# A change to a kernel

A Trainium2 kernel in raw Bass. Each change is traced through the code before it is run; then its result is given, and at the end why.

## The inputs

From the reference program:

~~~python
D_MODEL = 1024
BATCH = 1
SEQ = 256
DEPTH = 1
N_MIXERS = 2
N_ATTN_LAYERS = (DEPTH + N_MIXERS - 1) // N_MIXERS
N_FOURIER_LAYERS = DEPTH // N_MIXERS
N_DIFF_HEADS = 8
DIFF_HEAD_DIM = D_MODEL // N_DIFF_HEADS // 2
DIFF_V_DIM = 2 * DIFF_HEAD_DIM
Q_BLOCK = 128
N_FOURIER_GROUPS = 4
FOURIER_GROUP_DIM = D_MODEL // N_FOURIER_GROUPS
N_EXPERT_GROUPS = 4
EXPERTS_PER_GROUP = 4
N_EXPERTS = N_EXPERT_GROUPS * EXPERTS_PER_GROUP
EXPERT_TOP_K = 2
D_EXPERT = D_MODEL // 2
N_ADA = 6
ADA_INIT_SCALE = 0.5
EPS = 1e-6
N_ATTN_HEADS = 8
ATTN_HEAD_DIM = 64
KV_LATENT = 256
N_IDX_HEADS = 8
IDX_HEAD_DIM = 32
TOPK_MAX = 256
N_RWKV_HEADS = 8
RWKV_HEAD_DIM = 64
DECAY_LORA = 64
AAA_LORA = 64
GATE_LORA = 160
N_GROUPS = 4
EXPERTS_PER_GROUP_2 = 8
N_EXPERTS_2 = N_GROUPS * EXPERTS_PER_GROUP_2
D_EXPERT_2 = 512
TOP_K_EXPERTS = 2
NORM_EPS = 1e-6
GN_EPS = 64e-5
ATTN_W = N_ATTN_HEADS * ATTN_HEAD_DIM
RWKV_W = N_RWKV_HEADS * RWKV_HEAD_DIM
IDX_Q_W = N_IDX_HEADS * IDX_HEAD_DIM
def setup_inputs(seed=0):
    out = dict(first_inputs(seed))
    for name, value in second_inputs(seed + 1).items():
        if name != "x":
            out[name + "_2"] = value
    return out
def setup_inputs(seed=0):
    import zlib
    import numpy as np
    out = dict(_drawn_inputs(seed))
    spreads = {}
    factors = {'norm_mix': 6.666,
     'norm_ffn': 4.158,
     'attn_lam_q1': 3.155,
     'attn_lam_k1': 102.712,
     'attn_lam_q2': 6.639,
     'attn_lam_k2': 8.0,
     'attn_subln': 4.716,
     'router_group_b': 8.0,
     'router_expert_b': 7.964,
     'mix_norm_g_2': 4.313,
     'kv_norm_g_2': 28.621,
     'q_norm_g_2': 30.375,
     'k_norm_g_2': 32.938,
     'rwkv_w2_2': 5.41,
     'rwkv_a0_2': 7.459,
     'rwkv_k_k_2': 200.0,
     'rwkv_k_a_2': 8.0,
     'rwkv_ln_w_2': 200.0,
     'rwkv_ln_b_2': 197.439,
     'moe_norm_g_2': 14.388,
     'router_expert_bias_2': 32.474,
     'rwkv_w0_2': 2.686}
    for name, (base, spread) in spreads.items():
        noise = np.random.default_rng([zlib.crc32(name.encode()), seed]).standard_normal(out[name].shape)
        drawn = base * np.exp(spread * noise) if base else spread * noise
        out[name] = __import__('jax').numpy.asarray(drawn.astype(out[name].dtype))
    for name, factor in factors.items():
        out[name] = (out[name] * factor).astype(out[name].dtype)
    return out
~~~

## The kernel

This version passes the check below. Parts that the changes do not touch are left out, as marked.

~~~python
import math
from contextlib import ExitStack
import numpy as np
import concourse.bass as bass
from concourse import mybir
F32 = mybir.dt.float32
I32 = mybir.dt.int32
ALU = mybir.AluOpType
ACT = mybir.ActivationFunctionType
X = mybir.AxisListType.X
P = 128
S = 256
D = 1024
NT = S // P
KC = D // P
EPS = 1e-6
CELL = 4096
# ... lines 18 to 32 left out
def build(nc, inp, out, debug=None, until=99):
    ctx = ExitStack()
    with ctx:
# ... lines 36 to 38 left out
        def sem(name):
            if name not in sems:
                sems[name] = nc.alloc_semaphore(name)
            return sems[name]
# ... lines 43 to 59 left out
        v_step = chain(nc.vector, "v_chain")
# ... lines 61 to 64 left out
        tmp = sb("tmp", CELL)
        x_sb = sb("x_sb", NT * D)
        xn_sb = sb("xn_sb", NT * D)
        hT_sb = sb("hT_sb", KC * S)
        gate_rows = sb("gate_rows", 2 * D)
        ident = sb("ident", P)
        ones = sb("ones", P)
        before = sb("before", P)
# ... lines 73 to 78 left out
        modc = sb("modc", 4 * KC)
        small = sb("small", 64)
# ... lines 81 to 89 left out
        ps = [ctx.enter_context(nc.psum_tensor(f"ps{i}", [P, 512], F32)) for i in range(8)]
        x3 = x_sb[:, :].rearrange("p (t d) -> p t d", t=NT)
        xn3 = xn_sb[:, :].rearrange("p (t d) -> p t d", t=NT)
        hT = hT_sb[:, :].rearrange("p (c s) -> p c s", c=KC)
        g_b = gate_rows[:, :].rearrange("p (g d) -> p g d", g=2)
# ... lines 95 to 102 left out
        rowsA = tmp[:, 0:P]
        rowsC = tmp[0:16, 2 * P:3 * P]
# ... lines 105 to 108 left out
        PERM_COLS = ["norm_ffn", "ada_b_3", "ada_b_4", "moe_norm_g_2", "ada_b_2_3", "ada_b_2_4"]
        def colP(name):
            i = PERM_COLS.index(name)
            return colsP[:, i * KC:(i + 1) * KC]
        def load_perm(sp):
            vectors = (inp["norm_ffn"][0], inp["ada_b"][0, 3 * D:4 * D], inp["ada_b"][0, 4 * D:5 * D],
                       inp["moe_norm_g_2"][0], inp["ada_b_2"][0, 3 * D:4 * D], inp["ada_b_2"][0, 4 * D:5 * D])
# ... lines 116 to 119 left out
        lam = small[:, 0:8]
        N_ADA_P = 24
        FIRST_ADA = 8
        FIRST_COLS = 1
        def ada_source(w, m, kk):
            return w[2 * kk * P:(2 * kk + 2) * P, m * D:(m + 1) * D].rearrange("(k p) n -> p k n", p=P)
# ... lines 126 to 136 left out
        def load_ada(sp, pieces_):
            for i in pieces_:
                if ada_earlier(i):
                    sp.wait_ge(sem(f"ada_used{ada_turn(i)}"), ada_earlier(i))
                if i < FIRST_ADA:
                    sp.dma_start(first_slot(i), inp["ada_w"][0][i * P:(i + 1) * P, 0:2 * D]).then_inc(sem(f"ada_loaded{i}"), 16)
# ... lines 143 to 147 left out
        def ada_op(v, i, h):
            m, k = i // 4, 2 * (i % 4) + h
            a = acc[:, m * D:(m + 1) * D]
# ... lines 151 to 166 left out
        def load_ada2(sp, k):
# ... lines 168 to 170 left out
            sp.dma_start(ada2_at(k), inp["ada_w_2"][0][k * P:(k + 1) * P, 2 * D:6 * D]).then_inc(sem(f"ada2_loaded{k % 2}"), 16)
        def ada2_ready(eng, k):
            eng.wait_ge(sem(f"ada2_loaded{k % 2}"), 16 * (k // 2 + 1))
        def sum_ada2_cols(v, k):
            ada2_ready(v, k)
            w, s = ada2_at(k)[:, D:3 * D], cond[:, KC + k:KC + k + 1]
            if k == 0:
                ins = v.tensor_scalar(xn_sb[:, :], w, s, None, ALU.mult)
            else:
                v.wait_ge(sem("ada2_cols_summed"), k)
                ins = v.scalar_tensor_tensor(xn_sb[:, :], w, s, xn_sb[:, :], ALU.mult, ALU.add)
            ins.then_inc(sem("ada2_cols_summed"), 1)
        def sum_ada2_rows(v, k):
            ada2_ready(v, k)
            w, s = ada2_at(k).rearrange("p (m n) -> p m n", m=4)[:, 0:4:3, :], cond[:, KC + k:KC + k + 1]
            if k == 0:
                ins = v.tensor_scalar(g_b, w, s, None, ALU.mult)
            else:
                v.wait_ge(sem("ada2_rows_summed"), k)
                ins = v.scalar_tensor_tensor(g_b, w, s, g_b, ALU.mult, ALU.add)
            ins.then_inc(sem("ada2_rows_summed"), 1)
        def load_gate_bias(sp, i, dst):
            m = (2, 5)[i]
            sp.dma_start(dst, inp["ada_b_2"][0:1, m * D:(m + 1) * D]).then_inc(sem(f"g2_bias{i}"), 16)
        def gate_row2(pe, i, bank, bias):
            n = i % 2 * 512
            pe.wait_ge(sem(f"g2_bias{i // 2}"), 16)
            pe.matmul(bank[:, :], ones[:, :], g_b[:, i // 2, n:n + 512], start=True, stop=False)
            pe.matmul(bank[:, :], ones[0:1, :], bias[0:1, n:n + 512], start=False, stop=True).then_inc(sem("g2_psum"), 1)
        def gate_out2(act, i, bank):
            act.wait_ge(sem("g2_psum"), i + 1)
            act.activation(g_b[:, i // 2, i % 2 * 512:(i % 2 + 1) * 512], bank[:, :], ACT.Copy).then_inc(sem("g2_out"), 1)
        def mod_columns2(pe, n):
            vec = xn_sb[:, n * D:(n + 1) * D].rearrange("p (q c) -> p c q", c=KC)
            for c in range(KC):
                last = pe.matmul(ps[0][:, c:c + 1], vec[:, c, :], ones[:, 0:1], start=True, stop=True)
            last.then_inc(sem("modc2_psum"), 1)
        def ada_wait(eng, n):
            last = {}
            for i in range(n):
# ... lines 211 to 223 stand in the diff
            i = 4 * m + 3
            eng.wait_ge(sem(f"ada_used{ada_turn(i)}"), ada_earlier(i) + 1)
# ... lines 226 to 231 left out
        def ada_rows(pe, m, bank0, name):
            for n in range(2):
                last = pe.matmul(ps[bank0 + n][:, :], ones[:, :], acc[:, m * D + n * 512:m * D + (n + 1) * 512],
                                 start=True, stop=True)
            last.then_inc(sem(name), 1)
# ... lines 237 to 274 stand in the diff
            o = (c % 2) * S
            return hT[:, c, :], ps[4 + c // 2][:, o:o + S], modc[:, m + c:m + c + 1], modc[:, m + KC + c:m + KC + c + 1]
        HT_VECTOR, HT_SCALAR = (0, 1, 4, 5), (2, 3, 6, 7)
        def hT_vector(v, n):
            for c in HT_VECTOR:
                v.wait_ge(sem("hT_psum"), 4 * n + c // 2 + 1)
                dst, src, scale, shift = hT_args(n, c)
                v.tensor_scalar(dst, src, scale, shift, ALU.mult, ALU.add).then_inc(sem("hT_done_v"), 1)
        def hT_scalar(act, n):
            act.wait_ge(sem("modc_ready"), (1, 2, 3, 4)[n])
            for c in HT_SCALAR:
                act.wait_ge(sem("hT_psum"), 4 * n + c // 2 + 1)
# ... lines 287 to 289 left out
            eng.wait_ge(sem("hT_done_v"), 4 * n + len([x for x in HT_VECTOR if x <= c]))
# ... lines 291 to 295 left out
        def router_w(ne):
            w = router_width(ne)
            return tmp[:, 2048:2048 + KC * w].rearrange("p (c n) -> p c n", c=KC)
        part_logits = tmp[:, 3072:3072 + S]
        def router_pick(pool, ne):
            w = router_width(ne)
            p_step(pool.tensor_copy(unused[:, 0:4 + ne], ident[:, 0:4 + ne]))
            for j in range(1, P // w):
                ins = pool.tensor_tensor(unused[:, 0:4 + ne], unused[:, 0:4 + ne], ident[:, j * w:j * w + 4 + ne], ALU.add)
# ... lines 305 to 339 left out
        def start_sync(sp):
# ... lines 341 to 344 left out
            sp.dma_start(x3, inp["x"][0].rearrange("(t p) d -> p t d", p=P)).then_inc(sem("x_loaded"), 16)
# ... lines 346 to 371 left out
        def start_pool(pool):
            p_step(pool.memset(ident[:, :], 0.0))
            pool.affine_select(out=ident[:, :], in_=ident[:, :], compare_op=ALU.not_equal, fill=1.0, base=0,
                               pattern=[[-1, P]], channel_multiplier=1).then_inc(sem("ident"), 1)
# ... lines 376 to 380 left out
            p_step(pool.affine_select(out=before[:, :], in_=ones[:, :], compare_op=ALU.is_gt, fill=0.0, base=0,
# ... lines 382 to 386 left out
        def start_tensor(pe):
            pe.wait_ge(sem("ident"), 1)
            pe.wait_ge(sem("c_loaded"), 32)
            pe.transpose(ps[2][:, 0:16], rowsC, ident[0:16, 0:16]).then_inc(sem("c_psum"), 1)
# ... lines 391 to 397 stand in the diff
            pe.transpose(ps[0][:, 0:P], rowsA, ident[:, :]).then_inc(sem("colsA_psum"), 1)
            for k in range(6, 8):
                sum_first(pe, k)
            pe.wait_ge(sem("rows_0"), 1)
            for c in range(4):
                last = pe.transpose(ps[3][:, c * P:(c + 1) * P], rows_0[:, c * P:(c + 1) * P], ident[:, :])
            last.then_inc(sem("modc_psum"), 1)
        def start_scalar(act):
            act.wait_ge(sem("c_psum"), 1)
            act.activation(cond[:, :], ps[2][:, 0:16], ACT.Sigmoid).then_inc(sem("sig_c"), 1)
            rms_scalar(act, 0, xn_sb, ("x_loaded", 16, 16))
            act.wait_ge(sem("ada_used7"), 1)
            act.activation(rows_0, ps[1][:, :], ACT.Copy).then_inc(sem("rows_0"), 1)
# ... lines 411 to 417 stand in the diff
        U = H * NT
        qkT = tmp[:, :].rearrange("p (w h s) -> p w h s", w=2, h=H)
        v3 = xn3
# ... lines 421 to 423 left out
        aT = acc[:, 1536:2048].rearrange("p (b n) -> p b n", b=2)
        o_heads = side[:, 6144:8192]
# ... lines 426 to 432 stand in the diff
                return a.rearrange("p (j c) -> p j c", j=2) if len(ps_shift.shape) == 3 else a
            shift, scale = modc[:, vec_shift:vec_shift + KC], modc[:, vec_scale:vec_scale + KC]
            v_step(v.tensor_tensor(shaped(shift), ps_shift, shaped(ada_shift), ALU.add))
            v_step(v.tensor_tensor(shaped(scale), ps_scale, shaped(ada_scale), ALU.add))
            v.scalar_tensor_tensor(scale, scale, 1.0, norm_col, ALU.add, ALU.mult).then_inc(sem("modc_ready"), 1)
            v.wait_ge(sem("modc_ready"), count)
        def per_head(at, hs):
            return st_a[:, at:at + U].rearrange("p (t h) -> p t h", t=NT)[:, :, hs]
        def head_root(act, n, hs):
            act.wait_ge(sem("o_ms"), n + 1)
            act.activation(per_head(208, hs), per_head(224, hs), ACT.Sqrt).then_inc(sem("o_root"), 1)
        def norm_heads(v, n, hs):
            v.wait_ge(sem("o_sq"), U if n else U - 2)
            v.tensor_scalar(per_head(224, hs), per_head(128, hs), 1.0 / P, EPS, ALU.mult, ALU.add).then_inc(sem("o_ms"), 1)
            v.wait_ge(sem("o_root"), n + 1)
            v_step(v.reciprocal(per_head(240, hs), per_head(208, hs)))
# ... lines 449 to 453 left out
        def gate_add(v, i, bank0):
            v.wait_ge(sem("gb_loaded"), 32)
            v.wait_ge(sem("g_psum"), i + 1)
            for n in range(2):
                a = g_b[:, i, n * 512:(n + 1) * 512]
                ins = v.tensor_tensor(a, ps[bank0 + n][:, :], a, ALU.add)
            ins.then_inc(sem("g_out"), 1)
        if True:
            def attention_sync(sp):
# ... lines 463 to 469 left out
                for i, m in enumerate((2, 5)):
                    sp.dma_start(g_b[:, i, :], inp["ada_b"][0:1, m * D:(m + 1) * D].broadcast_to((P, D))).then_inc(
                        sem("gb_loaded"), 16)
                load_ada(sp, range(12, 24))
                sp.wait_ge(sem("v_psum"), H // 2)
                sp.dma_start(cell(4), w_cols(inp["attn_w_out"][0], 0, 512)).then_inc(sem("wo1_loaded0"), 16)
                load_expert(sp, 0, (0, 2))
                sp.wait_ge(sem("v_psum"), H)
# ... lines 478 to 484 left out
            def attention_tensor(pe):
# ... lines 486 to 508 left out
                def scores(u):
# ... lines 510 to 512 left out
                    if u >= 2:
                        pe.wait_ge(sem("att_biased"), u - 1)
# ... lines 515 to 518 left out
                def turn(u):
# ... lines 520 to 522 left out
                    for k in range(2):
                        last = pe.transpose(ps[4][:, k * P:(k + 1) * P], sS[:, u % 3, k * P:(k + 1) * P], ident[:, :])
# ... lines 525 to 536 left out
                def rows_b():
                    pe.wait_ge(sem("rowsB_loaded"), 16 * N_ROWS_B)
                    pe.transpose(ps[5][:, 0:P], rowsB, ident[:, :]).then_inc(sem("colsB_psum"), 1)
                for h in range(H):
                    a, b = 2 * h - 2, 2 * h - 1
                    if h < H:
# ... lines 543 to 545 left out
                    if h < H:
# ... lines 547 to 564 left out
                scores(U - 2)
                scores(U - 1)
                vec_ready(pe, 2)
# ... lines 568 to 574 stand in the diff
            def attention_scalar(act):
                hT_scalar(act, 0)
# ... lines 577 to 585 left out
                def square(u):
                    h, t = u // NT, u % NT
                    act.wait_ge(sem("att_o"), u + 1)
                    if u:
                        act.wait_ge(sem("o_sq"), u)
                    act.activation(unused[:, :], o3[:, t, h * P:(h + 1) * P], ACT.Square,
                                   accum_out=st_a[:, 128 + t * H + h:129 + t * H + h]).then_inc(sem("o_sq"), 1)
                for h in range(H + 1):
# ... lines 594 to 600 left out
                    if h == H:
                        load_sqrt(act, 0)
                    if h >= 2:
                        square(a - 2)
                        square(b - 2)
                    if h == H:
                        head_root(act, 0, slice(0, H - 1))
                    if h < H:
# ... lines 609 to 614 left out
                    if h < H:
# ... lines 616 to 618 left out
                square(U - 2)
                square(U - 1)
                head_root(act, 1, slice(H - 1, H))
            def attention_vector(v):
                v.wait_ge(sem("modc_psum"), FIRST_COLS)
                turned = ps[3][:, :].rearrange("p (c j r) -> p j c r", c=4, j=4)[:, :, :, 0]
                fill_modc(v, 1, 0, KC, turned[:, 0:2, :], turned[:, 2:4, :],
# ... lines 626 to 645 left out
                def first(u):
# ... lines 647 to 653 left out
                    ins.then_inc(sem("att_biased"), 1)
                    v.wait_ge(sem("att_biased"), u + 1)
# ... lines 656 to 659 left out
                def second(u):
# ... lines 661 to 663 left out
                    v_step(v.reciprocal(r, st_a[:, 4 * u + 2:4 * u + 4]))
# ... lines 665 to 672 left out
                for h in range(H + 1):
                    a, b = 2 * h - 2, 2 * h - 1
                    todo = [(i, k) for i in range(ada_at[h], ada_at[h + 1]) for k in range(2)]
                    def fill(n):
                        for _ in range(min(n, len(todo))):
                            ada_op(v, *todo.pop(0))
                    if h == 0:
# ... lines 680 to 686 stand in the diff
                        second(a)
                        second(b)
                        if h == H:
                            gate_add(v, 0, 6)
                            norm_heads(v, 0, slice(0, H - 1))
                        fill(2)
                        third(a)
                        fill(2)
                        third(b)
                    fill(2 * 3)
# ... lines 697 to 699 left out
        def load_router(sp, k, wg, we, bg, be):
# ... lines 701 to 705 left out
            if bg is not None:
                sp.dma_start(tmp[:, 2560:2560 + NG], bg.broadcast_to((P, NG))).then_inc(sem(f"router{k}"), 16)
            sp.dma_start(tmp[:, 2560 + NG:2560 + NG + ne], be.broadcast_to((P, ne))).then_inc(sem(f"router{k}"), 16)
        oT = hT
        def residual(v, g, i, name):
            t, n = g // 2, g % 2
            v.wait_ge(sem(name), g + 1)
            y = tmp[:, g * 512:(g + 1) * 512]
            v_step(v.tensor_tensor(y, ps[g][:, :], g_b[:, i, n * 512:(n + 1) * 512], ALU.mult))
            xs = x3[:, t, n * 512:(n + 1) * 512]
            v.tensor_tensor(xs, xs, y, ALU.add).then_inc(sem(name + "_x"), 1)
# ... lines 717 to 719 left out
        def output_sync(sp):
            load_router(sp, 0, inp["router_group_w"][0], inp["router_expert_w"][0].rearrange("d g e -> d (g e)"),
                        inp["router_group_b"], inp["router_expert_b"].rearrange("a g e -> a (g e)"))
            sp.wait_ge(sem("y1"), 4)
            load_expert(sp, 0, (4, 5))
        def output_pool(pool):
            pool.wait_ge(sem("att_scores"), U)
            clear_router(pool, 0, 16)
            pool.wait_ge(sem("o_sq"), U)
            router_pick(pool, 16)
        def output_tensor(pe):
            pe.wait_ge(sem("g_out"), 1)
            for n, step in enumerate(OT_STEPS):
                if n == 0:
                    pe.wait_ge(sem("o_normed"), 1)
                if step == (0, 1):
                    pe.wait_ge(sem("att_o"), U)
# ... lines 737 to 739 left out
                for c in step:
                    for t in range(NT):
                        o = (c % 2) * S + t * P
                        last = pe.transpose(ps[4 + c // 2][:, o:o + P], o3[:, t, c * P:(c + 1) * P], ident[:, :])
                last.then_inc(sem("oT_psum"), 1)
# ... lines 745 to 750 stand in the diff
                    if g == 0:
                        done = [x for x in OT_ORDER[:i + 1] if (x in OT_SCALAR) == (c in OT_SCALAR)]
                        pe.wait_ge(sem("oT_done_a" if c in OT_SCALAR else "oT_done_v"), len(done))
# ... lines 754 to 763 stand in the diff
            pe.wait_ge(sem("y1_x"), 4)
            ada_rows(pe, 5, 2, "g_psum")
        def output_scalar(act):
            for step in OT_STEPS:
                if step[0] in OT_SCALAR:
                    act.wait_ge(sem("oT_psum"), OT_STEPS.index(step) + 1)
# ... lines 770 to 776 stand in the diff
            norm_heads(v, 1, slice(H - 1, H))
            for step in OT_STEPS:
                if step[0] not in OT_SCALAR:
                    v.wait_ge(sem("oT_psum"), OT_STEPS.index(step) + 1)
# ... lines 781 to 792 stand in the diff
        Q_TAB = QROUNDS * NE_MAX + 4
        QUAD_TABLES = [acc[:, i * NT * Q_TAB:(i + 1) * NT * Q_TAB].rearrange("p (t n) -> p t n", t=NT) for i in range(3)]
# ... lines 795 to 809 left out
        def spare(e):
            return acc[:, 2048 + e * 2048:4096 + e * 2048] if e < 2 else tmp[:, 1792:3840]
# ... lines 812 to 814 left out
        def quad_slots(v, out_, tab, col):
            pos = QUAD_TABLES[0]
            for e in range(4):
                es = slice(e * QSLOTS, (e + 1) * QSLOTS)
                for t in range(NT):
                    p1, m1 = [a[:, t, col + e:col + e + 1] if isinstance(col, int) else a[:, t, bass.ds(col + e, 1)]
                              for a in (pos, tab)]
                    last = v.tensor_scalar(out_[:, t, es], slot_ids[:, 0:QSLOTS], p1, m1, ALU.is_equal, ALU.mult)
            return last
        quad_oh = tmp[:, 1024:1280].rearrange("p (t n) -> p t n", t=NT)
        def route(k, ne, has_bg):
# ... lines 826 to 828 left out
            bias = tmp[:, 2560:2560 + NR]
# ... lines 830 to 833 left out
            def t2(*dims):
                n = int(np.prod(dims))
                a = tmp[:, at[0]:at[0] + n]
# ... lines 837 to 851 left out
            if True:
                def route_pool(pool):
                    pool.iota(prio, pattern=[[-1, 8]], base=8, channel_multiplier=0,
                              allow_small_or_imprecise_dtypes=True).then_inc(sem("prio"), 1)
                    pool.memset(acc[:, 0:2 * D], 0.0)
# ... lines 857 to 869 left out
                def route_vector(v):
# ... lines 871 to 899 left out
                    v_step(v.reciprocal(gw, zs))
                    v.wait_ge(sem("d12_exp"), k + 1)
                    v_step(v.tensor_scalar(w1, d12, 1.0, None, ALU.add))
                    v_step(v.reciprocal(w1, w1))
# ... lines 904 to 934 left out
        def experts_quads(afterwards):
# ... lines 936 to 1065 left out
            def quads_scalar(act):
# ... lines 1067 to 1081 left out
                for h in range(2):
                    act.wait_ge(sem("q_y_done"), 2 * h + 2)
                    act.activation(x3[:, 1, h * 512:(h + 1) * 512], y_ps[2 + h][:, :], ACT.Copy).then_inc(sem("x_last1"), 1)
            def quads_vector(v):
                v.wait_ge(sem("g2_out"), 4)
                rounds = count_rounds(v)
                with v.Fori(0, rounds * NQ) as it:
# ... lines 1089 to 1100 left out
                    v.tensor_tensor(outb[:, 0:512], out_ps[0][:, :], g_b[:, 1, 0:512], ALU.mult).then_inc(sem("q_out0_done"), 1)
                    v.wait_ge(sem("q_used"), 6 * it + 6)
                    v.tensor_tensor(outb[:, 512:1024], out_ps[1][:, :], g_b[:, 1, 512:1024], ALU.mult).then_inc(
                        sem("q_out1_done"), 1)
                for h in range(2):
                    v.wait_ge(sem("q_y_done"), 2 * h + 1)
                    v.tensor_copy(x3[:, 0, h * 512:(h + 1) * 512], y_ps[h][:, :]).then_inc(sem("x_last0"), 1)
            return quads_sync, quads_tensor, quads_scalar, quads_vector
        def route_quads():
# ... lines 1110 to 1133 left out
            if True:
# ... lines 1135 to 1158 left out
                def route_vector(v):
# ... lines 1160 to 1215 left out
                    quad_slots(v, tmp[:, 1280:1536].rearrange("p (t n) -> p t n", t=NT), gate, 0).then_inc(sem("q_oh_done"), 1)
            return route_pool, route_tensor, route_scalar, route_vector
        def experts(k, ne, sides=None, afterwards=None, ahead=True):
# ... lines 1219 to 1263 left out
            with nc.Block() as block:
# ... lines 1265 to 1384 left out
                def _(v):
# ... lines 1386 to 1431 left out
                    for g in range(5):
                        if g < 4:
                            t, h = g // 2, g % 2
                            v.wait_ge(sem("y_done" + n), t + 1)
                            v.tensor_tensor(y_of(g), y_ps[g][:, :], g_b[:, 1, h * 512:(h + 1) * 512], ALU.mult).then_inc(
# ... lines 1437 to 1442 left out
        def ada2_side(eng, it):
            ws, a = acc[:, 2 * D:4 * D], acc[:, 0:2 * D]
            if eng is nc.sync:
                if not isinstance(it, int) or it:
                    eng.wait_ge(sem("ada2_row_used"), it)
                eng.dma_start(ws, inp["ada_w_2"][0][bass.ds(it * P, P), 0:2 * D]).then_inc(sem("ada2_row_loaded"), 16)
# ... lines 1449 to 1452 left out
        def after_first(sp, last_pair):
            sp.dma_start(g_b[:, 0, :], inp["norm_final"].rearrange("(a n) -> a n", a=1).broadcast_to((P, D))).then_inc(
# ... lines 1455 to 1582 left out
        def head_norm(v, sq, st, act_sem, who, a):
            v.wait_ge(sem(act_sem), at(who + "_sq"))
            v_step(v.tensor_reduce(st6[:, st:st + 16], sq.rearrange("p (g d) -> p g d", d=64), X, ALU.add))
            v.tensor_scalar(st6[:, st:st + 16], st6[:, st:st + 16], 1.0 / 64, EPS, ALU.mult, ALU.add).then_inc(sem("norm_vec"), 1)
            v.wait_ge(sem(act_sem), at(who + "_root"))
            v_step(v.reciprocal(st6[:, st:st + 16], st6[:, st + 16:st + 32]))
            g = a.rearrange("p (g d) -> p g d", d=64)
            v.tensor_tensor(g, g, st6[:, st:st + 16].unsqueeze(2).broadcast_to((P, 16, 64)), ALU.mult).then_inc(sem("norm_vec"), 1)
        q_tok = tmp[:, 0:1024].rearrange("p (t d) -> p t d", t=NT)
        kvl = tmp[:, 1024:1536].rearrange("p (t d) -> p t d", t=NT)
        qiT = tmp[:, 1536:2048].rearrange("p (c s) -> p c s", c=2)
        kiT = tmp[:, 2048:2304]
        wi_w = tmp[:, 3008:3072].rearrange("p (c n) -> p c n", c=KC)
        krep = tmp[:, 3072:4096].rearrange("p (c n) -> p c n", c=KC)
        w_idx = small[:, 24:40]
        omm = small[:, 40:55]
# ... lines 1599 to 1605 left out
        if True:
# ... lines 1607 to 1630 left out
            def project_pool(pool):
                pool.memset(mixed[:, 14, :], 0.0).then_inc(sem("mixed_zero"), 1)
                pool.wait_ge(sem("mixed_zero"), 1)
                for m in (M_STRICT, M_INCL, M_16, M_OFF, M_16L, chunk_of):
                    p_step(pool.memset(m, 0.0 if m is M_OFF else 1.0))
                def block_mask(m, size, upper, strict):
                    v3_ = m.rearrange("p (b n) -> p b n", n=size)
                    s_ = 1 if upper else -1
                    p_step(pool.affine_select(out=v3_, in_=v3_, compare_op=ALU.is_gt if strict else ALU.is_ge, fill=0.0,
                                              base=0, pattern=[[s_ * size, P // size], [s_, size]], channel_multiplier=-s_))
                    p_step(pool.affine_select(out=v3_, in_=v3_, compare_op=ALU.is_ge, fill=0.0, base=0,
                                              pattern=[[-size, P // size], [0, size]], channel_multiplier=1))
                    p_step(pool.affine_select(out=v3_, in_=v3_, compare_op=ALU.is_gt, fill=0.0, base=size,
# ... lines 1644 to 1649 left out
                p_step(pool.affine_select(out=chunk_of, in_=chunk_of, compare_op=ALU.is_ge, fill=0.0, base=0,
                                          pattern=[[-32, 4]], channel_multiplier=1))
                p_step(pool.affine_select(out=chunk_of, in_=chunk_of, compare_op=ALU.is_gt, fill=0.0, base=32,
                                          pattern=[[32, 4]], channel_multiplier=-1))
# ... lines 1654 to 1661 stand in the diff
                        p2_ready(pe, 0)
                    for c in range(KC):
# ... lines 1664 to 1692 left out
                    shifted_product(pe, m)
                for m in range(4, SHIFT_NOW):
# ... lines 1695 to 1701 stand in the diff
                    act.activation(q_tok[:, t, :], ps[t][:, :], ACT.Copy).then_inc(sem("pj_out"), 1)
                act.wait_ge(sem("pj_psum"), at("pj_kv", 1))
                act.activation(tmp[:, 1024:1536], ps[2][:, :], ACT.Copy).then_inc(sem("pj_out"), 1)
                act.wait_ge(sem("pj_out"), at("pj_q_out", 2))
                act.activation(acc[:, 4096:5120], tmp[:, 0:1024], ACT.Square).then_inc(sem("pj_out"), 1)
# ... lines 1707 to 1711 left out
                act.activation(st6[:, 4:6], st6[:, 2:4], ACT.Sqrt).then_inc(sem("pj_out"), 1)
                act.wait_ge(sem("norm_vec"), at("q_ms", 1))
                act.activation(st6[:, 32:48], st6[:, 16:32], ACT.Sqrt).then_inc(sem("pj_out"), 1)
                act.wait_ge(sem("pj_psum"), at("pj_qi", 1))
                act.activation(tmp[:, 1536:2048], ps[3][:, :], ACT.Copy).then_inc(sem("pj_out"), 1)
# ... lines 1717 to 1724 left out
                    shifted_own(act, m)
                for m in range(4, SHIFT_NOW):
# ... lines 1727 to 1736 stand in the diff
                for k in range(4):
                    sum_ada2_rows(v, k)
                    sum_ada2_cols(v, k)
                v.wait_ge(sem("pj_out"), at("lat_sq", 2))
                v.tensor_scalar(st6[:, 2:4], st6[:, 0:2], 1.0 / S, EPS, ALU.mult, ALU.add).then_inc(sem("norm_vec"), 1)
                v.wait_ge(sem("pj_out"), at("lat_root", 1))
                v_step(v.reciprocal(st6[:, 6:8], st6[:, 4:6]))
                v.tensor_tensor(kvl, kvl, st6[:, 6:8].unsqueeze(2).broadcast_to((P, NT, S)), ALU.mult).then_inc(sem("norm_vec"), 1)
                head_norm(v, acc[:, 4096:5120], 16, "pj_out", "q", tmp[:, 0:1024])
# ... lines 1746 to 1773 left out
        if True:
# ... lines 1775 to 1781 left out
            def sparse_pool(pool):
# ... lines 1783 to 1786 left out
                for t in range(NT):
                    pool.wait_ge(sem("idx_score"), t + 1)
                    pool.affine_select(out=work[:, t, :], in_=work[:, t, :], compare_op=ALU.is_ge, fill=-BIG, base=t * P,
                                       pattern=[[-1, S]], channel_multiplier=1).then_inc(sem("idx_causal"), 1)
                for t in range(NT):
                    ins = pool.affine_select(out=dst2[:, t, :], in_=dst2[:, t, :], compare_op=ALU.is_ge, fill=1.0e32, base=t * P,
                                             pattern=[[-1, S]], channel_multiplier=1)
                ins.then_inc(sem("dst2"), 1)
            def sparse_tensor(pe):
                pe.wait_ge(sem("idx_relu"), 16)
                pe.wait_ge(sem("norm_vec"), at("lat_normed", 1))
                for c in range(2):
                    for t in range(NT):
                        last = pe.transpose(ps[2][:, c * S + t * P:c * S + (t + 1) * P], kvl[:, t, c * P:(c + 1) * P], ident[:, :])
                last.then_inc(sem("turn_psum"), 1)
                pe.wait_ge(sem("norm_vec"), at("q_normed", 1))
                for c in range(4):
                    for t in range(NT):
                        last = pe.transpose(ps[c // 2][:, (c % 2) * S + t * P:(c % 2) * S + (t + 1) * P],
                                            q_tok[:, t, c * P:(c + 1) * P], ident[:, :])
# ... lines 1807 to 1821 left out
                for c in range(4):
                    for t in range(NT):
                        last = pe.transpose(ps[c // 2][:, (c % 2) * S + t * P:(c % 2) * S + (t + 1) * P],
                                            k_tok[:, t, c * P:(c + 1) * P], ident[:, :])
# ... lines 1826 to 1836 left out
                def turn(u):
# ... lines 1838 to 1842 left out
                    for k in range(2):
                        last = pe.transpose(ps[4 + u % 2][:, k * P:(k + 1) * P], ee[:, u % 2, k * P:(k + 1) * P], ident[:, :])
# ... lines 1845 to 1877 left out
            def sparse_scalar(act):
# ... lines 1879 to 1889 left out
                act.activation(st6[:, 64:80], st6[:, 48:64], ACT.Sqrt).then_inc(sem("k_act"), 1)
# ... lines 1891 to 2145 left out
        if True:
# ... lines 2147 to 2162 left out
            def recur_pool(pool):
                pool.wait_ge(sem("prep_act"), at("tok_out", 3))
                cm = chunk_of.unsqueeze(2).broadcast_to((P, 4, 64))
                for u in range(16):
# ... lines 2167 to 2172 left out
                    pool.memset(small[:, 60:61], 0.0).then_inc(sem("i_spread"), 1)
                    pool.wait_ge(sem("i_spread"), u + 1)
            def recur_tensor(pe):
# ... lines 2176 to 2200 left out
                def steps(u):
# ... lines 2202 to 2239 left out
                    def turned():
                        pe.wait_ge(sem("i_gh"), 2 * u + 1)
                        pe.matmul(ps[B][js, 0:P], mat(b, UH)[:, 64:P], ident[:, :], start=True, stop=True).then_inc(sem("i_sol"), 1)
# ... lines 2243 to 2306 left out
            def recur_vector(v):
                def steps(u):
                    h, t, js, q, b = inst(u)
                    B = 4 * b
                    def first():
# ... lines 2312 to 2314 left out
                        v.tensor_tensor(mat(b, PTA), mat(b, QTA), ident[:, :], ALU.add).then_inc(sem(f"i_q{b}"), 1)
# ... lines 2316 to 2337 left out
                    def maps():
                        v.wait_ge(sem("i_maps"), u + 1)
                        v.tensor_tensor(MT[js, q, 4 * t:4 * t + 4, :], ps[B + 2][js, 0:S].rearrange("p (c d) -> p c d", c=4),
                                        ident[js, js].unsqueeze(1).broadcast_to((64, 4, 64)), ALU.add).then_inc(sem("i_mdone"), 1)
# ... lines 2342 to 2353 left out
        if True:
# ... lines 2355 to 2359 left out
            def scan_tensor(pe):
# ... lines 2361 to 2408 left out
                for t in range(NT):
# ... lines 2410 to 2413 left out
                    for c in range(4):
                        last = pe.transpose(ps[6 + c // 2][:, (c % 2) * S + t * P:(c % 2) * S + (t + 1) * P],
                                            y_flat[:, t, c * P:(c + 1) * P], ident[:, :])
# ... lines 2417 to 2419 left out
            def scan_scalar(act):
                load_sqrt(act, 3)
                for t in range(NT):
# ... lines 2423 to 2425 left out
                    act.activation(st7[:, 8 * t:8 * t + 8], st7[:, 8 * t:8 * t + 8], ACT.Sqrt).then_inc(sem("y_root"), 1)
                for i in range(2):
                    gate_out2(act, i, ps[i])
            def scan_vector(v):
# ... lines 2430 to 2470 left out
                def divide(t):
# ... lines 2472 to 2476 left out
                    v_step(v.reciprocal(m, m))
# ... lines 2478 to 2493 left out
                v.wait_ge(sem("modc2_psum"), 1)
                v.tensor_tensor(modc[:, 3 * KC:4 * KC], ps[0][:, 0:KC], colP("ada_b_2_3"), ALU.add).then_inc(sem("modc2_out"), 1)
        mrg = acc[:, 2048:4096].rearrange("p (c s) -> p c s", c=8)
        mrg_half = acc[:, 0:2048].rearrange("p (c s) -> p c s", c=8)
        if True:
            def merge_sync(sp):
# ... lines 2500 to 2507 left out
                sp.wait_ge(sem("y3"), 4)
                load_group(sp, 0, 2)
                load_group(sp, 0, 3)
            def merge_tensor(pe):
# ... lines 2512 to 2523 left out
                for g in range(4):
# ... lines 2525 to 2527 left out
                    for c in range(KC):
# ... lines 2529 to 2543 stand in the diff
                pool.wait_ge(sem("y_psum"), 2)
                clear_router(pool, 1, NE_MAX)
                router_pick(pool, NE_MAX)
            def merge_vector(v):
                for m in range(8):
                    v.wait_ge(sem("branch"), m + 1)
                    y, h_, g_ = [a.rearrange("p (t n) -> p t n", t=NT) for a in
                                 (ps[4 + m % 4][:, 0:S], mrg_half[:, m, :], mrg[:, m, :])]
# ... lines 2552 to 2564 stand in the diff
                sp.wait_ge(sem(f"x_last{t}"), 2)
                sp.dma_start(out[0, t * P:(t + 1) * P, :], x3[:, t, :]).then_inc(sem("stored"), 16)
# ... lines 2567 to 2618 left out
OUT_SHAPE = (1, S, D)
# ... lines 2620 to 2634 left out
~~~

## The check

Each version is built for the chip and then run in the instruction-level simulator with its race detector on. The run must end, and the outputs must be finite and agree with the reference within bounds. A version can fail by a data race, a semaphore race, a deadlock, NaN or inf, wrong values, a read of memory that it has not written, or a refusal by the build. The simulator fills memory that was never written with NaN and refuses most reads of bytes that still belong to an earlier tile.

## Change 1, to the kernel above

~~~diff
--- before.py
+++ after.py
@@ -211,13 +211,13 @@
                 last[ada_turn(i)] = ada_earlier(i) + 1
             for slot, uses in last.items():
                 eng.wait_ge(sem(f"ada_used{slot}"), uses)
-        def ada_columns(pe, vecs, bank, name, chunks=None, perm=False):
+        def ada_columns(pe, vecs, out_, name, chunks=None, perm=False):
             for n, m in enumerate(vecs):
                 for j in range(KC):
                     if chunks is None or n * KC + j in chunks:
                         vec = acc[:, m * D:(m + 1) * D]
                         vec = vec.rearrange("p (q c) -> p c q" if perm else "p (c q) -> p c q", c=KC)
-                        last = pe.matmul(ps[bank][:, n * KC + j:n * KC + j + 1], vec[:, j, :],
+                        last = pe.matmul(out_[:, n * KC + j:n * KC + j + 1], vec[:, j, :],
                                          ones[:, 0:1], start=True, stop=True)
             last.then_inc(sem(name), 1)
         def vec_ready(eng, m):
@@ -237,38 +237,44 @@
         NORMS = ["norm1", "norm2", "final1", "norm3", "norm4"]
         def load_sqrt(act, col):
             act.activation(small[:, 16 + col:17 + col], ones[:, 0:1], ACT.Sqrt)
-        def rms_scalar(act, n, scr, ready):
-            for t in range(NT):
+        def rms_scalar(act, n, scr, ready, apart=False):
+            def square(t):
                 act.wait_ge(sem(ready[0]), ready[1 + t])
                 act.activation(scr[:, t * D:(t + 1) * D], x3[:, t, :], ACT.Square,
                                accum_out=small[:, 8 + t:9 + t]).then_inc(sem("ssq"), 1)
-            act.wait_ge(sem("ms_done"), n + 1)
-            act.activation(small[:, 12:14], small[:, 10:12], ACT.Sqrt).then_inc(sem("root"), 1)
-        def rms_vector(v, n, out3, weight=None, name="xn_ready", perm=False):
-            v.wait_ge(sem("ssq"), NT * (n + 1))
-            v.tensor_scalar(small[:, 10:12], small[:, 8:10], 1.0 / D, EPS, ALU.mult, ALU.add).then_inc(
+            def root(t):
+                act.wait_ge(sem("ms_done"), NT * n + t + 1)
+                act.activation(small[:, 12 + t:13 + t], small[:, 10 + t:11 + t], ACT.Sqrt).then_inc(sem("root"), 1)
+            square(0)
+            if apart:
+                root(0)
+                square(1)
+            else:
+                square(1)
+                root(0)
+            root(1)
+        def rms_vector(v, n, t, out3, weight=None, name="xn_ready", perm=False):
+            v.wait_ge(sem("ssq"), NT * n + t + 1)
+            v.tensor_scalar(small[:, 10 + t:11 + t], small[:, 8 + t:9 + t], 1.0 / D, EPS, ALU.mult, ALU.add).then_inc(
                 sem("ms_done"), 1)
-            v.wait_ge(sem("root"), n + 1)
-            v_step(v.reciprocal(small[:, 14:16], small[:, 12:14]))
-            for t in range(NT):
-                if perm:
-                    ins = v.tensor_scalar(out3[:, t, :].rearrange("p (c q) -> p c q", c=KC),
-                                          x3[:, t, :].rearrange("p (q c) -> p c q", c=KC),
-                                          small[:, 14 + t:15 + t], None, ALU.mult)
-                elif weight is None:
-                    ins = v.tensor_scalar(out3[:, t, :], x3[:, t, :], small[:, 14 + t:15 + t], None, ALU.mult)
-                else:
-                    ins = v.scalar_tensor_tensor(out3[:, t, :], x3[:, t, :], small[:, 14 + t:15 + t], weight,
-                                                 ALU.mult, ALU.mult)
+            v.wait_ge(sem("root"), NT * n + t + 1)
+            v_step(v.reciprocal(small[:, 14 + t:15 + t], small[:, 12 + t:13 + t]))
+            if perm:
+                ins = v.tensor_scalar(out3[:, t, :].rearrange("p (c q) -> p c q", c=KC),
+                                      x3[:, t, :].rearrange("p (q c) -> p c q", c=KC),
+                                      small[:, 14 + t:15 + t], None, ALU.mult)
+            elif weight is None:
+                ins = v.tensor_scalar(out3[:, t, :], x3[:, t, :], small[:, 14 + t:15 + t], None, ALU.mult)
+            else:
+                ins = v.scalar_tensor_tensor(out3[:, t, :], x3[:, t, :], small[:, 14 + t:15 + t], weight,
+                                             ALU.mult, ALU.mult)
             ins.then_inc(sem(name), 1)
-        def hT_tensor(pe, n):
-            pe.wait_ge(sem("xn_ready"), n + 1)
+        def hT_tensor(pe, n, t):
+            pe.wait_ge(sem("xn_ready"), NT * n + t + 1)
             for c in range(KC):
-                b = ps[4 + c // 2]
-                for t in range(NT):
-                    o = (c % 2) * S + t * P
-                    last = pe.transpose(b[:, o:o + P], xn3[:, t, c * P:(c + 1) * P], ident[:, :])
-                if c % 2:
+                o = (c % 2) * S + t * P
+                last = pe.transpose(ps[4 + c // 2][:, o:o + P], xn3[:, t, c * P:(c + 1) * P], ident[:, :])
+                if c % 2 and t == NT - 1:
                     last.then_inc(sem("hT_psum"), 1)
         def hT_args(n, c):
             m = 2 * (n % 2) * KC
@@ -391,7 +397,8 @@
             pe.wait_ge(sem("cond"), 1)
             for k in range(2):
                 sum_first(pe, k)
-            hT_tensor(pe, 0)
+            hT_tensor(pe, 0, 0)
+            hT_tensor(pe, 0, 1)
             for k in range(2, 6):
                 sum_first(pe, k)
             pe.wait_ge(sem("rowsA_loaded"), 16 * len(ROWS_A))
@@ -411,7 +418,8 @@
         def start_vector(v):
             v.wait_ge(sem("sig_c"), 1)
             v.tensor_tensor(cond[:, :], cond[:, :], ps[2][:, 0:16], ALU.mult).then_inc(sem("cond"), 1)
-            rms_vector(v, 0, xn3)
+            rms_vector(v, 0, 0, xn3)
+            rms_vector(v, 0, 1, xn3)
             v.wait_ge(sem("colsA_psum"), 1)
             v_step(v.tensor_copy(colsA[:, 0:nA], ps[0][:, 0:nA]))
         H = 8
@@ -426,7 +434,7 @@
         o3 = o_heads.rearrange("p (t d) -> p t d", t=NT)
         dist = (pos_t[:, 0:S], mask_t[:, 0:S])
         st_a = gate_t[:, 0:256]
-        ADA_STEPS = (0, 2, 2, 0, 3, 3, 3, 3, 0)
+        ADA_STEPS = (0, 2, 2, 0, 3, 3, 3, 2, 1)
         ada_at = [8 + sum(ADA_STEPS[:h]) for h in range(H + 2)]
         def fill_modc(v, count, vec_scale, vec_shift, ps_shift, ps_scale, norm_col, ada_shift, ada_scale):
             def shaped(a):
@@ -568,7 +576,11 @@
                 pe.wait_ge(sem("qk_out"), H)
                 pe.wait_ge(sem("v_out"), H)
                 ada_rows(pe, 2, 6, "g_psum")
+                vec_ready(pe, 4)
+                pe.wait_ge(sem("att_biased"), U - 1)
+                ada_columns(pe, (3,), ps[1][:, 0:KC], "modc_psum", perm=True)
                 turn(U - 2)
+                ada_columns(pe, (4,), ps[1][:, KC:2 * KC], "modc_psum", perm=True)
                 turn(U - 1)
                 av(U - 2)
                 av(U - 1)
@@ -680,7 +692,8 @@
                         cols_b()
                     if h:
                         first(a)
-                        fill(1)
+                        if h < H:
+                            fill(1)
                         first(b)
                         if h == 1:
                             lam_final()
@@ -745,6 +758,8 @@
             pe.wait_ge(sem("att_biased"), U)
             for g in range(4):
                 t, n = g // 2, g % 2
+                if g == 1:
+                    pe.wait_ge(sem("modc_ready"), 2)
                 if t == 0:
                     pe.wait_ge(sem(f"wo1_loaded{n}"), 16)
                 for i, c in enumerate(OT_ORDER):
@@ -754,10 +769,9 @@
                     last = pe.matmul(ps[g][:, :], oT[:, c, t * P:(t + 1) * P], cell(4 + n)[:, c, :],
                                      start=(i == 0), stop=(i == KC - 1))
                 last.then_inc(sem("y1"), 1)
-            pe.wait_ge(sem("y1_x"), 1)
-            vec_ready(pe, 4)
-            ada_columns(pe, (3, 4), 0, "modc_psum", perm=True)
-            hT_tensor(pe, 1)
+                if g == 2:
+                    hT_tensor(pe, 1, 0)
+            hT_tensor(pe, 1, 1)
             pe.wait_ge(sem("modc_ready"), 2)
             router_tensor(pe, 0, 16)
             vec_ready(pe, 5)
@@ -770,7 +784,7 @@
                     for c in step:
                         act.activation(oT[:, c, :], ps[4 + c // 2][:, (c % 2) * S:(c % 2 + 1) * S], ACT.Copy, scale=sub08).then_inc(
                             sem("oT_done_a"), 1)
-            rms_scalar(act, 1, xn_sb, ("y1_x", 2, 4))
+            rms_scalar(act, 1, xn_sb, ("y1_x", 2, 4), apart=True)
             hT_scalar(act, 1)
             router_scalar(act, 0)
         def output_vector(v):
@@ -781,12 +795,13 @@
                     for c in step:
                         v.tensor_scalar(oT[:, c, :], ps[4 + c // 2][:, (c % 2) * S:(c % 2 + 1) * S], sub08, None, ALU.mult).then_inc(
                             sem("oT_done_v"), 1)
-            for g in range(4):
-                residual(v, g, 0, "y1")
-            v.wait_ge(sem("modc_psum"), FIRST_COLS + 1)
+            v.wait_ge(sem("modc_psum"), FIRST_COLS + 2)
             v.wait_ge(sem("rows_loaded"), 16 * len(PERM_COLS))
-            fill_modc(v, 2, 2 * KC, 3 * KC, ps[0][:, 0:KC], ps[0][:, KC:2 * KC], colP("norm_ffn"), colP("ada_b_3"), colP("ada_b_4"))
-            rms_vector(v, 1, xn3, perm=True)
+            fill_modc(v, 2, 2 * KC, 3 * KC, ps[1][:, 0:KC], ps[1][:, KC:2 * KC], colP("norm_ffn"), colP("ada_b_3"), colP("ada_b_4"))
+            for t in range(NT):
+                for g in (2 * t, 2 * t + 1):
+                    residual(v, g, 0, "y1")
+                rms_vector(v, 1, t, xn3, perm=True)
             hT_vector(v, 1)
         QSLOTS = 32
         QROUNDS = S // QSLOTS
@@ -1654,8 +1669,9 @@
                 pool.wait_ge(sem("pj_shift"), 4)
                 pool.memset(lora[:, 1024:1536], 0.0).then_inc(sem("lora_zero"), 1)
             def project_tensor(pe):
-                ada_columns(pe, (0, 1), 0, "modc_psum")
-                hT_tensor(pe, 2)
+                ada_columns(pe, (0, 1), ps[0], "modc_psum")
+                hT_tensor(pe, 2, 0)
+                hT_tensor(pe, 2, 1)
                 hT_wait(pe, 2)
                 for t in range(NT):
                     if t == 0:
@@ -1695,7 +1711,7 @@
                     shifted_product(pe, m)
             def project_scalar(act):
                 rms_scalar(act, 2, xn_sb, ("x_new0", 2, 4))
-                rms_scalar(act, 3, xn_sb, ("x_ready", 1, 1))
+                rms_scalar(act, 3, xn_sb, ("x_ready", 1, 2))
                 hT_scalar(act, 2)
                 for t in range(NT):
                     act.wait_ge(sem("pj_psum"), at("pj_q", t + 1))
@@ -1727,10 +1743,12 @@
                     shifted_own(act, m)
             def project_vector(v):
                 v.wait_ge(sem("nf_loaded"), 16)
-                rms_vector(v, 2, x3, weight=g_b[:, 0, :], name="x_ready")
-                v.wait_ge(sem("modc_psum"), FIRST_COLS + 2)
+                for t in range(NT):
+                    rms_vector(v, 2, t, x3, weight=g_b[:, 0, :], name="x_ready")
+                v.wait_ge(sem("modc_psum"), FIRST_COLS + 3)
                 fill_modc(v, 3, 0, KC, ps[0][:, 0:KC], ps[0][:, KC:2 * KC], colA("mix_norm_g_2", 0, KC), colB("ada_b_2", 0, KC), colB("ada_b_2", KC, KC))
-                rms_vector(v, 3, xn3)
+                for t in range(NT):
+                    rms_vector(v, 3, t, xn3)
                 hT_vector(v, 2)
                 v.tensor_scalar(omm, colsB[:, MU0:MU0 + 15], -1.0, 1.0, ALU.mult, ALU.add).then_inc(sem("omm"), 1)
                 v.wait_ge(sem("hT_psum"), 12)
@@ -2529,15 +2547,17 @@
                         last = pe.matmul(ps[g][:, :], mrg[:, c, t * P:(t + 1) * P], out_w[n][:, c, :],
                                          start=(c == 0), stop=(c == KC - 1))
                     last.then_inc(sem("y3"), 1)
+                    if g == 2:
+                        hT_tensor(pe, 3, 0)
                 pe.wait_ge(sem("y3_x"), 1)
                 mod_columns2(pe, 1)
-                hT_tensor(pe, 3)
+                hT_tensor(pe, 3, 1)
                 router_tensor(pe, 1, 32)
                 for i in range(2, 4):
                     gate_row2(pe, i, ps[i], bias_ffn)
             def merge_scalar(act):
                 load_sqrt(act, 2)
-                rms_scalar(act, 4, tmp, ("y3_x", 2, 4))
+                rms_scalar(act, 4, tmp, ("y3_x", 2, 4), apart=True)
                 hT_scalar(act, 3)
                 router_scalar(act, 1)
             def merge_pool(pool):
@@ -2552,13 +2572,16 @@
                     v_step(v.tensor_tensor(h_, y, gates_sb[:, 2 + m // 4, m % 4, :, :], ALU.mult))
                     v.tensor_tensor(g_, h_, gates_sb[:, m // 4, m % 4, :, :], ALU.add).then_inc(sem("branch_out"), 1)
                 v.wait_ge(sem("g2_out"), 2)
-                for g in range(4):
-                    residual(v, g, 0, "y3")
+                for t in range(NT):
+                    for g in (2 * t, 2 * t + 1):
+                        residual(v, g, 0, "y3")
+                    if t:
+                        v.wait_ge(sem("modc2_psum"), 2)
+                    rms_vector(v, 4, t, xn3, perm=True)
                 v.wait_ge(sem("modc2_psum"), 2)
                 scale = modc[:, 2 * KC:3 * KC]
                 v_step(v.tensor_tensor(scale, ps[0][:, 0:KC], colP("ada_b_2_4"), ALU.add))
                 v.scalar_tensor_tensor(scale, scale, 1.0, colP("moe_norm_g_2"), ALU.add, ALU.mult).then_inc(sem("modc_ready"), 1)
-                rms_vector(v, 4, xn3, perm=True)
                 hT_vector(v, 3)
         def store(sp):
             for t in range(NT):
~~~

### Trace

1. Hunks in order.
- `ada_columns` takes an output view instead of a bank index.
- `rms_scalar`, `rms_vector`, `hT_tensor` are split per `t`; `ssq`, `ms_done`, `root`, `xn_ready` now count `NT*n+t+1`; `apart` roots t=0 before squaring t=1.
- Start calls are doubled.
- `ADA_STEPS` moves one piece from h=7 to h=8.
- The attention tail on PE writes vectors 3 and 4 into `ps[1]` columns 0:8 and 8:16.
- `fill(1)` is skipped at h=8.
- Output PE: g=1 waits `modc_ready` 2; `hT_tensor(pe, 1, 0)` after g=2.
- Output scalar: `apart=True`. Output vector: `fill_modc` first, from `ps[1]`, then residuals and norm per t.
- Project: doubled calls, `x_ready` waits (1, 2), `modc_psum` FIRST_COLS+3.
- Merge: `hT_tensor(pe, 3, 0)` inside the g loop, norm per t, and an added `modc2_psum` wait.

2. Counts of the norm semaphores. Norms run n=0..4. For n=0, `ssq` waits are 1, 2; for n=2, 5, 6; for n=4, 9, 10. Scalar makes one `ssq` and one `root` increment per t, and vector one `ms_done` per t, so each norm adds 2 to each. `xn_ready` is raised by n=0, 1, 3, 4 (n=2 raises `x_ready`), giving totals 2, 4, 6, 8. `hT_tensor` with n=0..3 waits 1/2, 3/4, 5/6, 7/8. They agree. `hT_psum` still rises only at odd c with t=1, so 4 per n, as `4 * n + c // 2 + 1` expects.

3. Can the unsplit `rms_scalar` stall? It does square(0), square(1), root(0), root(1). Vector's t=0 needs `ssq` 1, then root 1, which needs `ms_done` 1 and, in this order, that scalar has first passed square(1)'s wait. For n=3, square(0) waits `x_ready` 1 and square(1) waits 2, raised by the last op of each n=2 half. By then vector has consumed `small[:, 8+t]` and `small[:, 12+t]`, so the rewrites are ordered. No cycle.

4. `apart=True` in output: square(0) waits `y1_x` 2, root(0) waits `ms_done` 3, and square(1) waits `y1_x` 4. Vector does residual 0, 1, then norm t=0, then residual 2, 3. Norm t=0 needs ssq 3 and root 3, neither behind `y1_x` 4. The scratch is `xn_sb[:, t*D:(t+1)*D]`: square(1) writes the half that norm t=0 neither writes nor PE transposes. Disjoint.

5. `modc_psum`: start raises it to 1, the attention tail to 2 and 3, project to 4. Waits are FIRST_COLS=1, 3 and 4. All increments are on PE. The numbers match.

6. Ada pieces: `ada_at` is 8, 8, 10, 12, 12, 15, 18, 21, 23, 24. Piece 19, the last of vector 4, is summed at h=6; piece 23 at h=8, by `fill(2)`. `vec_ready(pe, 4)` waits for i=19, so `acc[:, 3072:5120]` is complete before the new matmuls. `vec_ready(pe, 5)` still comes later. At h=8 `todo` holds two operations, consumed whole even without the skipped fill.

7. `ps[1]` in the attention tail is written after `pe.wait_ge(sem("att_biased"), U - 1)`. Could unit 15's scores still be in that bank? `scores(u)` waits `att_biased` u-1, meaning unit u-2 has been read: a two-deep rotation. The value 15 shows unit 14 read, not unit 15. If unit 14's bank is `ps[1]`, or the rotation avoids it, the write is ordered; if unit 15's is `ps[1]`, it is not. The bank expression is among the left-out lines 510 to 518. The wait value itself fits a rotation in which unit 14 owns `ps[1]`; nothing printed contradicts that. This remains the open access.

8. Other uses of `ps[1]`: PE order puts both column sets before y1. g=0 writes `ps[0]`; g=1 writes `ps[1]` only after `modc_ready` 2. Vector reads `ps[1]` in two `v_step` adds before the op that raises `modc_ready` to 2, so the reads finish first. The PE second column set precedes vector's wait on 3, so there is no bank collision there. Each matmul has start and stop on its own columns; the Trainium skill's PSUM page says `first_mm` clears bits rather than data, so the earlier columns survive.

9. Does g=1's wait close a cycle? Vector reaches `fill_modc` after `norm_heads(v, 1, ...)` and the oT copies, which need the oT transposes issued before y1. It needs `modc_psum` 3, already issued on PE, and `rows_loaded` 96. `output_sync` as printed holds no `load_perm`, so that load sits in an earlier sync part, ahead of the y1 waits. No y1 product is needed. The chain is open-ended.

10. `hT_tensor(pe, 1, 0)` after g=2 writes `ps[4..7]`. At g=0 PE waited for all `oT_done` counts, so the oT reads of those banks are over. It waits `xn_ready` 3, which needs y1 1 and 2, both issued. The destination `hT` aliases `oT`, but it is written only after `hT_psum`, raised by t=1 after g=3; the PSUM and tensor pages state matmuls complete in program order. Later `ada_rows(pe, 5, 2)` is still behind `y1_x` 4.

11. Merge: `hT_tensor(pe, 3, 0)` waits `xn_ready` 7; vector gets there with y3 2 and scalar root(0). The branch reads of `ps[4..7]` precede on vector. `rms_vector(v, 4, 1)` writes `xn_sb[:, D:2D]`, which `mod_columns2(pe, 1)` reads: vector first waits `modc2_psum` 2. The first half was read by the column set that `modc2_psum` 1, waited in `scan_vector`, covers. `mod_columns2` writes `ps[0]` behind `y3_x` 1, after residual 0 read it. PE issues g=3 and the columns without needing t=1, so vector's wait is met.

12. Merge scratch `tmp`: square(0) overwrites columns 0:1024 after `y3_x` 2, where residuals 0 and 1 have finished with y; residuals 2 and 3 use 1024:2048, and square(1) waits 4. `gate_row2` for `ps[2]`, `ps[3]` follows `hT_tensor(pe, 3, 1)`, hence both residual reads.

13. Operands: `out_[:, ...]` slices work on both `ps[0]` and the `ps[1][:, 0:KC]` views. Vector adds have one PSUM input each. No new memory.

14. Weighing: the counts, rotations of `xn_sb` and waits for `ps[4..7]` close on printed lines. The riskiest new access is the early `ps[1]` write, closed by `att_biased` U-1 if unit 15 sits elsewhere; otherwise a race on that bank would be met first. The forecast is a pass, with that reservation.

Verdict before the run: it passes the check (chance of passing: 75 in 100).

### Result

The version failed with a data race.

~~~text
RaceCondition: Single-core race (core 0)
READ(modc) without proper synchronization with prior op WRITE(modc) which is DVE instruction #1001, but this READ is only synchronized with DVE instructions through #1000.
Prior Instruction I-7237 : DVE TensorScalarPtr wait:S[v_chain]>=270 out=[dt.float32@modc_set+16:[[32, 128], [1, 8]]] in=[dt.float32@modc_set+16:[[32, 128], [1, 8]], 1, dt.float32@colsP_set+24:[[48, 128], [1, 8]]] op0=AluOpType.add reverse0=False op1=AluOpType.mult reverse1=False apply_transpose=False is_tensor_scalar_addr=False is_scalar_tensor_tensor=True is_tensor_tensor_scan=False negate_second_output=False  update:S[modc_ready]++1
Current Instruction I-7239 : DVE TensorScalarPtr wait:S[hT_psum]>=13 out=[dt.float32@hT_sb_set:[[2048, 128], [1, 256]]] in=[dt.float32@ps4_set:[[512, 128], [1, 256]], dt.float32@modc_set+16:[[32, 128], [1, 1]], dt.float32@modc_set+24:[[32, 128], [1, 1]]] op0=AluOpType.mult reverse0=False op1=AluOpType.add reverse1=False apply_transpose=False is_tensor_scalar_addr=False is_scalar_tensor_tensor=False is_tensor_tensor_scan=False negate_second_output=False  update:S[hT_done_v]++1
~~~

## Trying a fix

In the message, DVE #1001 (I-7237) writes `modc` columns 16 to 23, waits for `v_chain` 270 and raises `modc_ready`. I-7239 is the c=0 `tensor_scalar` of `hT_vector(v, 3)`; it waits only for `hT_psum` 13 and reads column 16, ordered through #1000. In `merge_vector` the write is the bare `scalar_tensor_tensor`. The old `rms_vector(v, 4, ...)` after it waited for `root`, which followed its later `ms_done`, and so covered the write. The change removes that line and runs both halves of norm 4 before the write. `hT_psum` 13 depends on `xn_ready` 8, raised before it. Vector needs a wait for its own completed write. `fill_modc` has that wait for counts 1 to 3, so the uses for n=0 to 2 are covered; this is the fourth increment, as `hT_scalar` counts it. A wait there keeps the split norm.

~~~diff
--- before.py
+++ after.py
@@ -2583,4 +2583,5 @@
                 v_step(v.tensor_tensor(scale, ps[0][:, 0:KC], colP("ada_b_2_4"), ALU.add))
                 v.scalar_tensor_tensor(scale, scale, 1.0, colP("moe_norm_g_2"), ALU.add, ALU.mult).then_inc(sem("modc_ready"), 1)
+                v.wait_ge(sem("modc_ready"), 4)
                 hT_vector(v, 3)
         def store(sp):
~~~

`modc_ready` reaches 4 exactly when I-7237 completes, so every `hT_vector(v, 3)` read of the scale follows it. The increment precedes the wait on the same engine and depends only on `modc2_psum` 2, so no cycle arises. The remaining risk is a second fault behind this one, above all `router_tensor` reusing `ps[0]` before vector's scale add; its waits on `hT` chunks likely order that. A pass is the likelier outcome. Chance of passing: 88 in 100.

The patched version passed the check.

The run confirms that the added wait for `modc_ready` 4 cures the race; the patched version was not run on a chip. It gives up neither the split norm nor an overlap, since the first `hT` operation needs that write anyway. The forecast's "depends only on `modc2_psum` 2" is false: the increment's own instruction also waits for `v_chain` 270. The order of `router_tensor` on `ps[0]` was a guess at left-out lines.

## Why change 1 failed

The rule that decides the case is on the Trainium skill's VectorE page: the drain between two Vector instructions does not make a same-engine read-after-write safe. A stale `[P,1]` scalar operand was measured there, so a chip is exposed too, though the PE wait may hide it; not run.

Before the change, norm 4 stood between the write and the read, and its `root` wait went through ACT back to a later Vector operation.

The trace in hindsight. Step 11 is where the fault was missed. It checks the merge for `ps[4..7]`, `xn_sb` and `ps[0]`, and step 12 adds `tmp`, but no step lists the waits left between the `modc` write and `hT_vector(v, 3)`. Of the merge's Vector part, step 1 notes only "norm per t, and an added `modc2_psum` wait", not that the norm changed sides of the `scale` update.

Step 8 treats `modc_ready` for the output part only. The printed `hT_vector`, unlike `hT_scalar`, waits only for `hT_psum`, so the printed lines showed the fault.

Step 14 leaves `modc` out; its naming of the early `ps[1]` write as the riskiest new access and its forecast of a pass were wrong. Step 7's open `ps[1]` access is unchanged in the patched version, and the check reported no race on it. The counts in steps 2, 5 and 6 recount correctly.

To carry over. When a block with its own waits is moved from between a write and a read on VectorE, check that the remaining waits reach that write itself, not only the op before it or another engine's unrelated progress.
